# A change to a kernel

A Trainium2 kernel in Tile. Each change is traced through the code before it is run; then its result is given, and at the end why.

## The inputs

From the reference program:

~~~python
D_MODEL = 1024
BATCH = 1
SEQ = 512
DEPTH = 2
GRID_W = 64
HEAD_DIM = 64
NA_HEADS = D_MODEL // 128
NA_WIDTH = NA_HEADS * HEAD_DIM
NA_KH_MAX = 8
NA_KW = 16
GQA_HEADS = D_MODEL // 128
GQA_KV_HEADS = max(1, GQA_HEADS // 4)
GQA_WIDTH = GQA_HEADS * HEAD_DIM
GQA_KV_WIDTH = GQA_KV_HEADS * HEAD_DIM
Q_BLOCK = 128
ROPE_THETA = 10000.0
ROPE_AXIS_DIM = HEAD_DIM // 2
SG_WIDTH = D_MODEL // 2
SG_GROUPS = SG_WIDTH // HEAD_DIM
SG_CHUNK = 128
N_BRANCH = 3
LN_EPS = 1e-5
RMS_EPS = 1e-6
DEEPNORM_ALPHA = (2.0 * DEPTH) ** 0.25
DEEPNORM_BETA = (8.0 * DEPTH) ** -0.25
IN_SPLITS = (NA_WIDTH, NA_WIDTH, NA_WIDTH, NA_WIDTH,
             GQA_WIDTH, GQA_KV_WIDTH, GQA_KV_WIDTH, GQA_WIDTH,
             SG_WIDTH, SG_WIDTH, SG_WIDTH,
             N_BRANCH * D_MODEL)
IN_WIDTH = 4 * NA_WIDTH + 2 * GQA_WIDTH + 2 * GQA_KV_WIDTH + 3 * SG_WIDTH + N_BRANCH * D_MODEL
DEPTH_2 = 1
FOX_HEADS = 8
FOX_HEAD_DIM = 64
FOX_WIDTH = FOX_HEADS * FOX_HEAD_DIM
SSD_HEADS = 8
def setup_inputs(seed=0):
    out = dict(first_inputs(seed))
    for name, value in second_inputs(seed + 1).items():
        if name != "x":
            out[name + "_2"] = value
    return out
def setup_inputs(seed=0):
    import zlib
    import numpy as np
    out = dict(_drawn_inputs(seed))
    spreads = {}
    factors = {'b_in': 3.345,
     'na_rpb': 8.0,
     'q_norm_g': 8.0,
     'k_norm_g': 8.0,
     'sg_ln_g': 8.0,
     'sg_ln_b': 8.0,
     'sg_b': 8.0,
     'fox_f_bias_2': 2.712}
    for name, (base, spread) in spreads.items():
        noise = np.random.default_rng([zlib.crc32(name.encode()), seed]).standard_normal(out[name].shape)
        drawn = base * np.exp(spread * noise) if base else spread * noise
        out[name] = __import__('jax').numpy.asarray(drawn.astype(out[name].dtype))
    for name, factor in factors.items():
        out[name] = (out[name] * factor).astype(out[name].dtype)
    return out
~~~

## The kernel

This version passes the check below. Parts that the changes do not touch are left out, as marked.

~~~python
from collections import deque
from contextlib import ExitStack
import numpy as np
import concourse.bass as bass
import concourse.tile as tile
from concourse import mybir
F32 = mybir.dt.float32
F32R = mybir.dt.float32r
BF16 = mybir.dt.bfloat16
I32 = mybir.dt.int32
AF = mybir.ActivationFunctionType
ALU = mybir.AluOpType
AX = mybir.AxisListType
PSUM = bass.MemoryType.PSUM
DRAM = bass.MemoryType.DRAM
P = 128
S = 512
NEG = -1e30
LO = (0, 8, 24, 32)
class Net:
    def __init__(self, ctx, tc, a, out, dump=None, upto=99):
        self.tc, self.nc, self.a, self.out = tc, tc.nc, a, out
# ... lines 23 to 25 left out
        self.cp = ctx.enter_context(tc.tile_pool(name="const", bufs=1))
        self.sb = ctx.enter_context(tc.tile_pool(name="sb", bufs=1))
        self.wp = ctx.enter_context(tc.tile_pool(name="wp", bufs=4))
        self.sm = ctx.enter_context(tc.tile_pool(name="sm", bufs=6))
        self.ps = ctx.enter_context(tc.tile_pool(name="ps", bufs=1, space=PSUM))
        self.dr = ctx.enter_context(tc.tile_pool(name="dr", bufs=1, space=DRAM))
# ... lines 32 to 34 left out
    def nm(self, s):
        self.n += 1
        return f"{s}_{self.n}"
    def b2(self, dt=F32, shape=(P, 512)):
        return self.sb.tile(list(shape), dt, tag="b2", name=self.nm("b2"), bufs=NB2)
    def ld(self, shape=(P, 512)):
        return self.sb.tile(list(shape), F32, tag="ld", name=self.nm("ld"), bufs=NLD)
    def tmp(self, shape=(P, 512)):
        return self.sb.tile(list(shape), F32, tag="tmp", name=self.nm("tmp"), bufs=NTMP)
    def psum(self, tag, shape=(P, 512)):
        return self.ps.tile(list(shape), F32, tag=tag, name=self.nm("ps" + tag), bufs=PSB[tag])
    def small(self, w, dt=F32):
        return self.sm.tile([P, w], dt, tag=f"sm{w}", name=self.nm("sm"))
    def d(self, key, ap):
        if key in self.dump:
            self.nc.sync.dma_start(self.dump[key], ap)
    def load_w(self, src):
        nc, n = self.nc, src.shape[-1]
        hi = self.wp.tile([P, 1088], F32R, tag="whi", name=self.nm("wh"), bufs=NW)
        lo = self.wp.tile([P, 1088], F32R, tag="wlo", name=self.nm("wl"), bufs=NW)
        for o in range(0, min(n, 1024), 512):
            c = slice(o, n if o else min(n, 512))
            raw = self.wp.tile([P, 576], F32, tag="raw", name=self.nm("wr"), bufs=NR)[:, :c.stop - o]
            nc.sync.dma_start(raw, src[:, c])
            nc.scalar.copy(hi[:, c], raw)
            eng = nc.gpsimd if self.lo_gp[self.nlo % len(self.lo_gp)] else nc.vector
            eng.tensor_tensor(lo[:, c], raw, hi[:, c].bitcast(F32), op=ALU.subtract)
            self.nlo += 1
        return hi, lo
    def split(self, src, scale=None):
        nc = self.nc
        hi, lo = self.b2(F32R), self.b2(F32R)
        if scale is None:
            nc.scalar.copy(hi, src)
            nc.vector.tensor_tensor(lo, src, hi.bitcast(F32), op=ALU.subtract)
        else:
            nc.scalar.mul(hi, src, scale)
            nc.vector.scalar_tensor_tensor(lo, src, scale, hi.bitcast(F32), op0=ALU.mult, op1=ALU.subtract)
        return hi, lo
    def mm3(self, ps, ws, xs, first=True, last=True):
        n = len(ws)
        mm = self.nc.tensor.matmul
        for k, ((wh, wl), (xh, xl)) in enumerate(zip(ws, xs)):
            mm(ps, wh, xh, start=(first and k == 0), stop=False)
            mm(ps, wh, xl, start=False, stop=False)
            mm(ps, wl, xh, start=False, stop=(last and k == n - 1))
    def fm(self, src, w=None):
        hi, lo = w or self.load_w(src)
        ps = self.psum("mm")
        self.mm3(ps, [(hi[:, k * P:k * P + P], lo[:, k * P:k * P + P]) for k in range(8)],
                 [(self.xh[:, k], self.xl[:, k]) for k in range(8)])
        return ps
    def fm2(self, srcs):
        ws = [self.load_w(s) for s in srcs]
        pss = [self.psum("mm") for _ in srcs]
        for c in (slice(0, 256), slice(256, 512)):
            for (hi, lo), ps in zip(ws, pss):
                self.mm3(ps[:, c], [(hi[:, k * P:k * P + P], lo[:, k * P:k * P + P]) for k in range(8)],
                         [(self.xh[:, k, c], self.xl[:, k, c]) for k in range(8)])
        return pss
    def tm(self, srcs, use):
        for _ in self.jobs([self.tm_job(srcs, use)]):
            pass
    def jobs(self, js, ahead=2):
        held, i = deque(), 0
        for srcs, body in js:
            while i < len(js) and (not held or sum(len(js[k][0]) for k in range(i - len(held), i + 1)) <= ahead + 1):
                held.append([self.load_w(s) for s in js[i][0]])
                i += 1
            yield from body(held[0])
            held.popleft()
    def fm_job(self, src, use):
        def body(ws):
            hi, lo = ws[0]
            ps = self.psum("mm")
            xs = [(self.xh[:, k], self.xl[:, k]) for k in range(8)]
            ws = [(hi[:, k * P:k * P + P], lo[:, k * P:k * P + P]) for k in range(8)]
            for k in range(0, 8, 2):
                self.mm3(ps, ws[k:k + 2], xs[k:k + 2], k == 0, k == 6)
                if k == 6:
                    use(ps)
                yield
        return [src], body
    def tm_job(self, srcs, use):
        def body(un):
            m = 8 // len(srcs)
            n = srcs[0].shape[-1] // m
            ws = [(hi[:, k * n:k * n + n], lo[:, k * n:k * n + n]) for hi, lo in un for k in range(m)]
            for t in range(4):
                xs = [(self.xh[:, k, t * P:t * P + P], self.xl[:, k, t * P:t * P + P]) for k in range(8)]
                ps = self.psum("mm", (P, n))
                for k in range(0, 8, m):
                    self.mm3(ps, xs[k:k + m], ws[k:k + m], k == 0, k == 8 - m)
                    if k == 8 - m:
                        use(t, ps)
                    yield
        return srcs, body
    def fill(self, n=1, drain=False):
        while self.queue and (n > 0 or drain):
            try:
                next(self.queue[0])
                n -= 1
            except StopIteration:
                self.queue.popleft()
    def bc(self, off, n=512):
        t = self.ld()
        self.nc.sync.dma_start(t[:, :n], self.a["rows"][:, off:off + n].to_broadcast([P, n]))
        return t
    def row(self, name, n, part=0):
        return self.bc(self.a["roff"][name] + part, n)
    def col(self, name, i=0, n=1):
        o = self.a["coff"][name] + i
        return self.cols[:, o:o + n]
    def load_x(self, t):
        for i in range(2):
            self.nc.sync.dma_start(self.acc[2 * t + i], self.a["x"][t * P:t * P + P, i * 512:i * 512 + 512])
    def consts(self):
        nc, a, cp = self.nc, self.a, self.cp
        self.acc = [cp.tile([P, 512], F32, name=f"acc{i}") for i in range(8)]
        self.hd = self.dr.tile([S, 1024], F32, name="hd")
# ... lines 155 to 157 left out
        for _ in range(20):
            nc.tensor.matmul(self.psum("mm"), z[:, :P], z, start=True, stop=True)
        gb = [self.row("ln_in_" + n, 512, 512 * i) for i in range(2) for n in "gb"]
        self.ln_in = gb[::2], gb[1::2]
        self.ident = cp.tile([P, P], F32, name="ident")
        nc.sync.dma_start(self.ident, a["ident"])
        self.mhalf = cp.tile([P, 16], F32, name="mhalf")
        nc.vector.memset(self.mhalf, -0.5)
    def consts2(self):
        nc, a, cp = self.nc, self.a, self.cp
        nco = a["cols"].shape[1]
        self.cols = cp.tile([P, nco], F32, name="cols")
        nc.sync.dma_start(self.cols, a["cols"])
        self.hcols = cp.tile([P, nco], F32, name="hcols")
        nc.vector.tensor_scalar(self.hcols, self.cols, 0.5, None, op0=ALU.mult)
        self.ecols = cp.tile([P, 8], F32, name="ecols")
        for l in range(2):
            nc.vector.tensor_scalar(self.ecols[:, 4 * l:4 * l + 4], self.col(f"b{l}", 0, 4), 0.125, None, op0=ALU.mult)
        def bf(name, shape):
            st = self.ld(shape=(P, shape[1]))
            nc.sync.dma_start(st[:shape[0], :shape[1]], a[name])
            t = cp.tile(list(shape), BF16, name=name + "b")
            nc.vector.tensor_copy(t, st[:shape[0], :shape[1]])
            return t
        self.namask = cp.tile([P, 3, 32], F32, name="namask")
        nc.sync.dma_start(self.namask, a["namask"])
        self.causal = bf("causal", (P, P))
        self.causalT = bf("causalT", (P, 512))
        self.ones = cp.tile([P, 1], F32, name="ones")
        nc.vector.memset(self.ones, 1.0)
    def hcol(self, name, i=0, n=1):
        o = self.a["coff"][name] + i
        return self.hcols[:, o:o + n]
    def ln_tok(self, t, pre, g, b, alpha, add, keep, warm=0):
        nc = self.nc
        m = 4 if alpha is None else 2
        w = 1024 // m
        st = self.sm.tile([P, 4, 6], F32, tag="bnst", name=self.nm("bnst"))[:, :m]
        for i in range(m):
            nc.vector.bn_stats(st[:, i], pre[i * 2 // m][:, i * w % 512:i * w % 512 + w])
        mv = self.small(2)
        nc.vector.bn_aggr(mv, st)
        ve = self.small(1)
        nc.vector.tensor_scalar(ve, mv[:, 1:2], 1e-5, None, op0=ALU.add)
        rs = self.small(1)
        nc.gpsimd.tensor_tensor(rs, ve, self.mhalf[:, :1], op=ALU.pow)
        hs = []
        for i in range(2):
            h = self.b2()
            nc.vector.scalar_tensor_tensor(h, pre[i], mv[:, 0:1], g[i], op0=ALU.subtract, op1=ALU.mult)
            nc.vector.scalar_tensor_tensor(h, h, rs, b[i], op0=ALU.mult, op1=ALU.add)
            hs.append(h)
        if alpha is None:
            return hs
        for i in range(2):
# ... lines 213 to 218 left out
        for _ in range(warm):
            nc.tensor.matmul(self.psum("mm"), self.ident, hs[1], start=True, stop=True)
        for i in range(2):
            nc.scalar.mul(pre[i], hs[i], alpha)
            if add is not None:
                nc.gpsimd.tensor_tensor(pre[i], pre[i], add[i], op=ALU.add)
            if not keep:
                nc.sync.dma_start(self.hd[t * P:t * P + P, i * 512:i * 512 + 512], pre[i])
    def pre(self, t):
        return self.acc[2 * t:2 * t + 2]
    def load_h(self):
        for t in range(4):
            for i in range(2):
                self.nc.sync.dma_start(self.acc[2 * t + i], self.hd[t * P:t * P + P, i * 512:i * 512 + 512])
    def new_x(self):
        self.xh = self.sb.tile([P, 8, S], F32R, tag="xh", name=self.nm("xh"))
        self.xl = self.sb.tile([P, 8, S], F32R, tag="xl", name=self.nm("xl"))
    def rows2(self, name):
        return [self.row(name, 512, 512 * i) for i in range(2)]
    def softmax(self, src, mx, n, scale):
        nc = self.nc
        nm = self.small(1)
        nc.vector.tensor_scalar(nm, mx, -scale, None, op0=ALU.mult)
        e = self.b2()
        sm = self.small(1)
        nc.scalar.activation(e[:, :n], src, AF.Exp, bias=nm, scale=scale, accum_out=sm)
        r = self.small(1)
        nc.vector.reciprocal(r, sm)
        return e, r
    def weights_T(self, e, n):
        nc = self.nc
        pt = self.psum("t", (P, 4, P))
        for i in range(n):
            nc.tensor.transpose(pt[:, i], e[:, i * P:i * P + P], self.ident)
        pe = self.b2(shape=(P, 4, P))
        nc.scalar.copy(pe[:, :n], pt[:, :n])
        return pe
    def heads_q(self, src, scale=1.0):
        nc, out = self.nc, []
        for s in range(2):
            r, o = slice(64 * s, 64 * s + 64), slice(64 - 64 * s, 128 - 64 * s)
            q = self.b2(F32R)
            nc.scalar.mul(q[r], src[r], scale)
            nc.vector.scalar_tensor_tensor(q[o], src[r], scale, q[r].bitcast(F32), op0=ALU.mult, op1=ALU.subtract)
            out.append(q)
        return out
    def heads_k(self, src):
        nc, out = self.nc, []
        for s in range(2):
            r, o = slice(64 * s, 64 * s + 64), slice(64 - 64 * s, 128 - 64 * s)
            k, lo = self.b2(F32R), self.b2(F32R)
            nc.scalar.copy(k[r], src[r])
            nc.scalar.copy(k[o], src[r])
            nc.vector.tensor_tensor(lo[r], src[r], k[r].bitcast(F32), op=ALU.subtract)
            nc.scalar.copy(lo[o], lo[r].bitcast(F32))
            out.append((k, lo))
        return out
    def z_gate(self, bias_name, bi, out):
        nc = self.nc
        def use(ps):
            t = self.tmp()
            nc.scalar.activation(t, ps, AF.Tanh, bias=self.hcol(bias_name, bi), scale=0.5)
            nc.scalar.activation(out, ps, AF.Identity, bias=self.col(bias_name, bi))
            nc.vector.scalar_tensor_tensor(out, t, 1.0, out, op0=ALU.add, op1=ALU.mult)
        return use
    def gqa(self, l, zs):
# ... lines 285 to 302 left out
        add = self.rows2("b_out0") if l == 0 else None
        def kv(t, ps):
            nc.vector.tensor_tensor(k4[:, t], ps[:, :P], bk[:, :P], op=ALU.add)
            v, pv = vs[t // 2][:, t % 2], ps[:, P:256].rearrange("p (g d) -> p g d", g=2)
            nc.scalar.copy(v[:, ::3], pv)
            nc.vector.tensor_tensor(v[:, 1:3], pv, v[:, ::3].bitcast(F32), op=ALU.subtract)
        def qq(c):
            def use(t, ps):
                nc.vector.tensor_tensor(q4[t][:, c * 256:c * 256 + 256], ps, bq[:, c * 256:c * 256 + 256], op=ALU.add)
            return use
# ... lines 313 to 330 left out
        def norm_rope(u, tc_, ts_, split):
# ... lines 332 to 341 left out
            A, B = self.b2(shape=sh), self.b2(shape=sh)
# ... lines 343 to 345 left out
            if split == "k":
                A, B = (x.rearrange("p t g d -> p (t g) d") for x in (A, B))
# ... lines 348 to 363 left out
        def rot(t):
            return norm_rope(q4[t].rearrange("p (h d) -> p h d", d=64),
                             tabs[0][:, t, None].to_broadcast([P, 8, 64]), tabs[0][:, 4 + t, None].to_broadcast([P, 8, 64]), "q")
# ... lines 367 to 391 left out
        def weights(i):
            t, h = steps[i]
            ps = self.psum("s")
            q = qT[h // 4][:, (h % 4) * P:(h % 4) * P + P]
            g = h // 4
            nc.tensor.matmul(ps, q, kT[g][0], start=True, stop=False)
            nc.tensor.matmul(ps, q, kT[g][1], start=False, stop=True)
            mx = self.small(1)
            nc.vector.reduce_max(mx, ps, axis=AX.X)
            e, r = self.softmax(ps, mx, 512, 0.125)
            nc.gpsimd.tensor_scalar(e, e, r, None, op0=ALU.mult)
            return e
        def turn(i):
            pt = self.psum("t", (P, 2, 2, P))
            for k in range(2):
                for s in range(2):
                    o = (2 * (i % 2) + k) * P
                    nc.tensor.transpose(pt[:, k, s], es[i - i % 2 + s][:, o:o + P], self.ident)
            hi, lo = (self.b2(F32R, (P, 2, 2 * P)) for _ in range(2))
            pt = pt.rearrange("p k s q -> p k (s q)")
            nc.scalar.copy(hi, pt)
            nc.vector.tensor_tensor(lo, pt, hi.bitcast(F32), op=ALU.subtract)
            return hi, lo
        def values(i):
            g, (hi, lo), cols = steps[i][1] // 4, pes.pop(i), po[:, steps[i][1] // 4]
            for k in range(2):
                v, n = vs[i % 2][:, k, 2 * g:2 * g + 2].rearrange("p x d -> p (x d)"), 2 * (i % 2) + k
                nc.tensor.matmul(cols, v, hi[:, k], start=(n == 0), stop=False)
                nc.tensor.matmul(cols, v, lo[:, k], start=False, stop=(n == 3))
        def gate(t, i):
            y = self.b2(shape=(P, 2, P))
            for g in range(2):
                r, o = slice(64 * g, 64 * g + 64), slice(64 - 64 * g, 128 - 64 * g)
                yr = y[r].rearrange("p s q -> p (s q)")
                nc.scalar.copy(yr, po[o, g])
                nc.vector.scalar_tensor_tensor(yr, po[r, g], self.col(f"gvb{l}")[r], yr, op0=ALU.add, op1=ALU.add)
            for s in range(2):
                z = zs[i + s][:, t * P:t * P + P]
                nc.gpsimd.tensor_tensor(z, y[:, s], z, op=ALU.mult)
# ... lines 431 to 457 left out
        def sgv(t, ps):
            if not rows:
                rows.extend(self.row(f"sg{l}", 512, 512 * i) for i in range(3))
            vb, vg, vo = rows
            nc.vector.tensor_tensor(sv[t], ps, vb, op=ALU.add)
            st, mv, ve, rs = self.small(6), self.small(2), self.small(1), self.small(1)
            nc.vector.bn_stats(st, sv[t])
            nc.vector.bn_aggr(mv, st)
            nc.vector.tensor_scalar(ve, mv[:, 1:2], 1e-5, None, op0=ALU.add)
            nc.gpsimd.tensor_tensor(rs, ve, self.mhalf[:, :1], op=ALU.pow)
            nc.vector.scalar_tensor_tensor(sv[t], sv[t], mv[:, 0:1], vg, op0=ALU.subtract, op1=ALU.mult)
            nc.vector.scalar_tensor_tensor(sv[t], sv[t], rs, vo, op0=ALU.mult, op1=ALU.add)
        def nav(t, ps):
            v = self.tmp()
            nc.scalar.copy(v, ps)
            nc.sync.dma_start(vd[t * P:t * P + P], v)
        def ug(gp):
            def use(ps):
                nc.vector.scalar_tensor_tensor(uz[gp], ps, self.col(f"b{l}", 26 + gp), uz[gp], op0=ALU.add, op1=ALU.mult)
            return use
# ... lines 478 to 506 left out
    def na(self, l, vd):
# ... lines 508 to 510 left out
        def qj(hp):
            def use(ps):
                qf = self.tmp()
                nc.scalar.activation(qf.rearrange("p (j r c) -> p r j c", j=4, r=8), ps.rearrange("p (r j c) -> p r j c", j=4, r=8),
                                     AF.Identity, bias=self.ecols[:, 4 * l + hp:4 * l + hp + 1], scale=0.125)
                qs[hp] = self.heads_q(qf)
            return self.fm_job(fm[hp], use)
        def kj(hp):
            def use(ps):
                kf = self.tmp()
                nc.scalar.activation(kf.rearrange("p (c r) -> p r c", r=8), ps.rearrange("p (r c) -> p r c", r=8),
                                     AF.Identity, bias=self.col(f"b{l}", 4 + hp))
                kzs[hp] = self.heads_k(kf)
            return self.fm_job(fm[4 + hp], use)
        def zj(hp):
            def use(ps):
                ys[hp] = self.b2()
                self.z_gate(f"b{l}", 12 + hp, ys[hp])(ps)
            return self.fm_job(fm[8 + hp], use)
# ... lines 530 to 536 left out
        def load(hp):
# ... lines 538 to 545 left out
            for s in range(2):
                t = self.ld(shape=(P, 48, 8))
                nc.sync.dma_start(t, a[f"rpb{l}"][2 * hp + s])
                bts[hp].append(t)
        def bias(i):
            if i == len(steps):
                return
            hp, j = steps[i]
            if j == 2:
                bms[i] = bms[i - 1]
                return
            bms[i] = self.b2(shape=(P, 2, 32, 8))
            x0 = (16, 8, 8, 0)[j]
            for s in range(2):
                nc.gpsimd.tensor_tensor(bms[i][:, s], bts[hp][s][:, x0:x0 + 32],
                                        self.namask[:, (0, 1, 1, 2)[j], :, None].to_broadcast([P, 32, 8]), op=ALU.add)
# ... lines 562 to 616 left out
    def merge(self, *args, **kw):
        out = []
        for _ in self.merge_gen(out, *args, **kw):
            pass
        return out
# ... lines 622 to 626 left out
        def gj(dt):
            return self.gate_job(ts, dt, r, gates, bname, b0, self.tmp)
# ... lines 629 to 652 left out
    def gate_job(self, ts, dt, r, gates, bname, b0, buf):
        def use(ps):
            ts[dt] = buf()
            self.nc.scalar.activation(ts[dt], ps, AF.Tanh, bias=self.hcol(bname, b0 + 8 * r + dt), scale=0.5)
        return self.fm_job(gates(8 * r + dt), use)
    def proj_res_ln(self, groups, scale, g, b, alpha, add, keep=False, last=False, ln=True):
        nc = self.nc
        def put(t, ps, off, n):
            hv = self.pre(t)[off // 512][:, off % 512:off % 512 + n]
            nc.vector.scalar_tensor_tensor(hv, ps, scale, hv, op0=ALU.mult, op1=ALU.add)
        def unit(s, n):
            hi, lo = self.load_w(s)
            return [(hi[:, k * n:k * n + n], lo[:, k * n:k * n + n]) for k in range(s.shape[-1] // n)]
        def part(t, xs):
            return [(h[:, t * P:t * P + P], l[:, t * P:t * P + P]) for h, l in xs]
# ... lines 668 to 692 left out
    def layer1(self, l):
        nc, a = self.nc, self.a
        fm, wbr = a[f"w1fm{l}"], a[f"wbr{l}"]
        def merge(f, *args, **k):
            return f(*args, wbr, lambda i: fm[24 + i], f"b{l}", 38, **k)
        def step():
            if l or ready:
                next(self.prep, None)
        vd = self.dr.tile([S, 512], F32, name=f"vd{l}")
# ... lines 702 to 719 left out
        alpha, add = (2.0 ** 0.5, self.rows2("b_out1")) if l == 0 else (2.0 ** 0.25, None)
# ... lines 721 to 726 left out
    def fdt(self, fd):
        nc, a = self.nc, self.a
        ps = self.psum("t")
        R = slice(0, 40)
# ... lines 731 to 743 left out
        D, CS, DT = self.b2(), self.b2(), self.b2()
        nc.vector.memset(D, 0.0)
        F, T = slice(0, 8), slice(32, 40)
# ... lines 747 to 755 left out
        self.csd = self.dr.tile([40, 512], F32, name="csd")
# ... lines 757 to 762 left out
        cc = self.sb.tile([P, 4, 48], F32, tag="cc", name="cc")
        nc.vector.tensor_copy(cc, pc)
        self.cc = cc
        yield
    def bcast_row(self, out, r):
        self.nc.sync.dma_start(out, self.csd[r:r + 1].to_broadcast([out.shape[0], 512]))
    def fox(self, xb, zz, step):
# ... lines 770 to 772 left out
        fd = self.b2(shape=(P, 4, 5, 8))
        nc.gpsimd.memset(fd, 0.0)
        def vv(c):
            def use(t, ps):
                nc.scalar.copy(v[t][:, c * 256:c * 256 + 256], ps[:, :256])
                if c:
                    nc.vector.tensor_copy(fd[:, t, ::4], ps[:, 256:].rearrange("p (g h) -> p g h", g=2))
            return use
        def qj(hp):
            def use(ps):
                q[hp] = self.heads_q(ps, 0.125)
            return self.fm_job(fm[hp], use)
        def kj(hp):
            def use(ps):
                kz[hp] = self.heads_k(ps)
            return self.fm_job(fm[4 + hp], use)
        def xj(i):
            def use(ps):
                z = self.conv(ps, lambda k: self.hcol("cw", 5 * i + k), 4, self.hcol("cw", 5 * i + 4))
                t = self.tmp()
                nc.scalar.activation(t, z, AF.Tanh)
                nc.vector.scalar_tensor_tensor(z, t, 1.0, z, op0=ALU.add, op1=ALU.mult)
                xb[i] = z
            return self.fm_job(fm[12 + i], use)
        js = [self.tm_job([a[f"w2tm{c}"][0, 0], a[f"w2tm{c}"][0, 1]], vv(c)) for c in (1, 0)] + [qj(0), kj(0)]
        def zj(i):
            def use(ps):
                z = zz[i] = self.b2()
                t = self.tmp()
                nc.scalar.activation(t, ps, AF.Tanh, scale=0.5)
                nc.vector.scalar_tensor_tensor(z, t, 1.0, ps, op0=ALU.add, op1=ALU.mult)
            return self.fm_job(fm[8 + i], use)
        def uj(F):
            return self.fm_job(fm[18 + F], lambda ps: self.s5_in(F, ps))
# ... lines 807 to 818 left out
        def sums(hp):
            cks[hp] = []
            for s in range(2):
                c, m = self.b2(), self.b2()
                self.bcast_row(c, 2 * hp + s)
                nc.gpsimd.tensor_tensor(m.rearrange("p (t q) -> p t q", t=4), c.rearrange("p (t q) -> p t q", t=4),
                                        self.causal[:, None].to_broadcast([P, 4, P]), op=ALU.subtract)
                cks[hp].append((c, m))
        sums(0)
        self.fill(4)
        def weights(hp, t):
# ... lines 830 to 833 left out
            for s in range(2):
                qt, (kh, kl) = q[hp][s][:, t * P:t * P + P], kz[hp][s]
                nc.tensor.matmul(pss[s][:, :nn], qt, kh[:, :nn], start=True, stop=False)
                nc.tensor.matmul(pss[s][:, :nn], qt, kl[:, :nn], start=False, stop=True)
            mx, nm, sm, r = (self.small(2) for _ in range(4))
            for s in range(2):
                c, m = cks[hp][s]
                nc.vector.tensor_tensor_reduce(out=es[s][:, :n], in0=pss[s][:, :n], in1=m[:, :n], op0=ALU.subtract, op1=ALU.max,
                                               scale=1.0, scalar=-3e38, accum_out=mx[:, s:s + 1])
                if t < 3:
                    nc.gpsimd.tensor_copy(m[:, n - P:n], c[:, n - P:n])
            cq = self.cc[:, t, 2 * hp:2 * hp + 2]
            nc.vector.scalar_tensor_tensor(nm, mx, -1.0, cq, op0=ALU.mult, op1=ALU.subtract)
            nc.vector.tensor_tensor(nm, nm, cq, op=ALU.add)
            for s in range(2):
                nc.scalar.activation(es[s][:, :n], es[s][:, :n], AF.Exp, bias=nm[:, s:s + 1], accum_out=sm[:, s:s + 1])
            nc.vector.reciprocal(r, sm)
            for s in range(2):
                nc.vector.tensor_scalar(es[s][:, :n], es[s][:, :n], r[:, s:s + 1], None, op0=ALU.mult)
# ... lines 853 to 883 left out
                                                 start=(k == 0), stop=(k == t + i - 1))
                    nc.scalar.copy(ys[hp][:, t * P - P:t * P + P], po.rearrange("p i q -> p (i q)"))
                if t == 3:
                    self.d(f"fox_{hp}", ys[hp])
            self.fill(1)
            step(1)
        while xb[5] is None:
            self.fill(1)
        return ys
    def conv(self, ps, col, k, bias):
        nc = self.nc
        acc = self.b2()
        nc.scalar.activation(acc, ps, AF.Identity, bias=bias, scale=col(k - 1))
        for d in range(1, k):
            nc.vector.scalar_tensor_tensor(acc[:, d:], ps[:, :S - d], col(k - 1 - d), acc[:, d:], op0=ALU.mult, op1=ALU.add)
        return acc
    def ssd(self, xb, zz, step):
        nc, a = self.nc, self.a
        fm = a["w2fm"]
        xs, bm, cm = xb[:4], xb[4], xb[5]
        pl = self.psum("s", (P, 4, 8))
        nc.tensor.matmul(pl, self.ident[:, 127:128].to_broadcast([P, P]), self.cc[:, :, 32:40], start=True, stop=True)
        tot = self.sm.tile([P, 4, 8], F32, tag="tot", name="tot", bufs=1)
        nc.scalar.activation(tot, pl, AF.Exp)
        de = self.sm.tile([P, 4, 8], F32, tag="de", name="de", bufs=1)
        nc.vector.tensor_tensor(de, pl, self.cc[:, :, 32:40], op=ALU.subtract)
        nc.scalar.activation(de, de, AF.Exp)
        ncs = self.sm.tile([P, 4, 8], F32, tag="ncs", name="ncs", bufs=1)
        nc.vector.tensor_scalar(ncs, self.cc[:, :, 32:40], -1.0, None, op0=ALU.mult)
        pt = self.psum("t")
        for c in range(4):
            nc.tensor.transpose(pt[:, c * P:c * P + P], bm[:, c * P:c * P + P], self.ident)
        bt = self.b2()
        nc.scalar.copy(bt, pt)
        xdt, st, xes = [], [], []
        def state(c):
            xe, pst = xes[c], self.psum("s", (P, 4, 64))
            for g in range(2):
                nc.tensor.matmul(pst[64 * g:64 * g + 64], bt[:, c * P + 64 * g:c * P + 64 * g + 64], xe[:, 4 * g:4 * g + 4],
                                 start=True, stop=True)
            z = self.sb.tile([P, 4, 64], F32, tag="st", name=self.nm("st"), bufs=3)
            if c == 0:
                nc.vector.tensor_copy(z, pst)
            else:
                for g in range(2):
                    r = slice(64 * g, 64 * g + 64)
                    nc.vector.tensor_tensor(z[r], st[-1][r], tot[r, c, 4 * g:4 * g + 4, None].to_broadcast([64, 4, 64]), op=ALU.mult)
                nc.vector.tensor_tensor(z, z, pst, op=ALU.add)
            st.append(z)
        for c in range(4):
            pt = self.psum("t")
            for f in range(4):
                nc.tensor.transpose(pt[:, f * P:f * P + P], xs[f][:, c * P:c * P + P], self.ident)
            xd = self.b2(shape=(P, 8, 64))
            nc.vector.tensor_tensor(xd, pt.rearrange("p (h d) -> p h d", d=64), self.cc[:, c, 40:48, None].to_broadcast([P, 8, 64]), op=ALU.mult)
            xdt.append(xd)
            self.fill(1)
            step(1)
            if c < 3:
                xes.append(self.b2(shape=(P, 8, 64)))
                nc.gpsimd.tensor_tensor(xes[c], xd, de[:, c, :, None].to_broadcast([P, 8, 64]), op=ALU.mult)
            if c:
                state(c - 1)
                self.fill(1)
        def sums(j):
            out = [self.b2() for _ in range(3)]
            for s in range(2):
                self.bcast_row(out[s], 32 + 2 * j + s)
                nc.gpsimd.tensor_tensor(out[s], out[s], self.causalT, op=ALU.add)
                self.bcast_row(out[2][64 * s:64 * s + 64], 32 + 2 * j + s)
            return out
        nxt = sums(0)
        cmz = []
        for g in range(2):
            z = self.b2()
            nc.gpsimd.memset(z[64 - 64 * g:128 - 64 * g], 0.0)
            nc.vector.tensor_copy(z[64 * g:64 * g + 64], cm[64 * g:64 * g + 64])
            cmz.append(z)
        ms, mts, cbs = [], {}, {}
        def decay(j):
            nonlocal nxt
            g = j // 2
            if j % 2 == 0:
                cbs[g] = self.psum("s")
                for c in range(4):
                    nc.tensor.matmul(cbs[g][:, c * P:c * P + P], bm[:, c * P:c * P + P], cmz[g][:, c * P:c * P + P], start=True, stop=True)
            *pbs, e = nxt
            nxt = sums(j + 1) if j < 3 else None
            for s in range(2):
                h = 2 * j + s
                m = pbs[s]
                for c in range(4):
                    nc.scalar.activation(m[:, c * P:c * P + P], m[:, c * P:c * P + P], AF.Exp, bias=ncs[:, c, h:h + 1])
                nc.vector.tensor_tensor(m, m, cbs[g], op=ALU.mult)
                self.fill(1)
                step(1)
            nc.scalar.activation(e, e, AF.Exp)
            mts[j] = pbs, e
        decay(0)
        for j in range(4):
            if j < 3:
                decay(j + 1)
            g, (mt, e) = j // 2, mts.pop(j)
            pd = self.psum("t")
            for c in range(4):
                for s in range(2):
                    h = 2 * j + s
                    nc.tensor.matmul(pd[64 * s:64 * s + 64, c * P:c * P + P], xdt[c][:, h], mt[s][:, c * P:c * P + P], start=True, stop=True)
            po = self.psum("t")
            for c in range(1, 4):
                for s in range(2):
                    hh = (2 * j + s) % 4
                    nc.tensor.matmul(po[64 * s:64 * s + 64, c * P:c * P + P], st[c - 1][:, hh], cmz[g][:, c * P:c * P + P],
                                     start=True, stop=True)
            y = self.b2()
            nc.vector.scalar_tensor_tensor(y, xs[j], self.col("dskip", j), pd, op0=ALU.mult, op1=ALU.add)
            self.fill(1)
            step(1)
            nc.vector.tensor_tensor(e[:, P:], po[:, P:], e[:, P:], op=ALU.mult)
            nc.vector.tensor_tensor(y[:, P:], y[:, P:], e[:, P:], op=ALU.add)
            while zz[j] is None:
# ... lines 1005 to 1008 left out
        for g in range(2):
# ... lines 1010 to 1016 left out
            for t in range(4):
                nc.tensor.matmul(pr[:, t:t + 1], sq[0][:, t * P:t * P + P], self.ones[:, :1], start=True, stop=True)
            r = self.small(4)
            nc.vector.tensor_scalar(r, pr, 1.0 / 256, 4e-5, op0=ALU.mult, op1=ALU.add)
            r2 = self.small(4)
            nc.gpsimd.tensor_tensor(r2, r, self.mhalf[:, :4], op=ALU.pow)
            self.fill(3)
            pb = self.psum("t")
            for t in range(4):
                nc.tensor.matmul(pb[:, t * P:t * P + P], r2[:, t:t + 1].to_broadcast([P, P]), self.ident, start=True, stop=True)
            for j in range(2):
                y = ms[2 * g + j]
# ... lines 1029 to 1032 left out
    def s5_params(self):
        nc, a = self.nc, self.a
        W = 272
# ... lines 1036 to 1039 left out
        def new():
            return self.b2()[:, :W]
        v = nc.vector
        lre = new()
        v.tensor_scalar(lre, ar, -1e-4, None, op0=ALU.min)
        def exp(x, out):
            n, r, q = new(), new(), new()
            ov = new()
            v.tensor_scalar(ov, x, 89.0, None, op0=ALU.is_ge)
            v.tensor_scalar(r, x, -104.0, 88.7, op0=ALU.max, op1=ALU.min)
            v.tensor_scalar(n, r, 1.4426950408889634, MAGIC, op0=ALU.mult, op1=ALU.add)
            v.tensor_scalar(n, n, -MAGIC, None, op0=ALU.add)
# ... lines 1052 to 1060 left out
            n1, n2 = (self.b2(I32)[:, :W] for _ in range(2))
            v.tensor_scalar(r, n, -64.0, 64.0, op0=ALU.max, op1=ALU.min)
            v.tensor_tensor(n, n, r, op=ALU.subtract)
            v.tensor_scalar(n1, r, 127.0, 8388608.0, op0=ALU.add, op1=ALU.mult)
# ... lines 1065 to 1067 left out
            v.tensor_tensor(q, q, n2.bitcast(F32), op=ALU.mult)
            v.tensor_scalar(ov, ov, 3.0e38, None, op0=ALU.mult)
            v.scalar_tensor_tensor(out, ov, 3.0e38, q, op0=ALU.mult, op1=ALU.add)
        step = new()
        yield from exp(ls, step)
# ... lines 1073 to 1082 left out
        for c in (6.28125, 0.00193500518798828125, 3.0199159819567529e-07):
            v.scalar_tensor_tensor(arg, n, -c, arg, op0=ALU.mult, op1=ALU.add)
        v.tensor_scalar(arg, arg, PI, -PI, op0=ALU.min, op1=ALU.max)
        sn, cs = new(), new()
        yield
        nc.scalar.activation(cs, arg, AF.Sin, scale=0.5)
        nc.scalar.activation(sn, arg, AF.Sin)
        v.tensor_tensor(cs, cs, cs, op=ALU.mult)
        v.tensor_scalar(cs, cs, -2.0, 1.0, op0=ALU.mult, op1=ALU.add)
        self.magb = self.cp.tile([P, 16], F32, name="magb")
# ... lines 1093 to 1096 left out
        for k in range(9):
# ... lines 1098 to 1101 left out
            n1, n3 = (self.sm.tile([P, 16], F32, tag="cw", name=self.nm("cw"), bufs=16) for _ in range(2))
            n2 = self.sm.tile([P, 16], F32, tag="cn", name=self.nm("cn"), bufs=2)
# ... lines 1104 to 1132 left out
        self.tabd = self.dr.tile([4, 2, P, 512], F32, name="tabd")
# ... lines 1134 to 1151 left out
        def cmul(eng, o, x, y, neg=False):
            u1, u2 = (self.tmp(shape=(P, 16, 16)) for _ in range(2))
            eng.tensor_tensor(u1, x[0], y[0], op=ALU.mult)
            eng.tensor_tensor(u2, x[1], y[1], op=ALU.mult)
            eng.tensor_tensor(o[0], u1, u2, op=(ALU.subtract, ALU.add)[neg])
            u1, u2 = (self.tmp(shape=(P, 16, 16)) for _ in range(2))
            eng.tensor_tensor(u1, x[0], y[1], op=ALU.mult)
            eng.tensor_tensor(u2, x[1], y[0], op=ALU.mult)
            eng.tensor_tensor(o[1], u1, u2, op=(ALU.add, ALU.subtract)[neg])
# ... lines 1161 to 1167 left out
        self.lbd = self.dr.tile([4, 4, P, 256], F32, name="lbd")
# ... lines 1169 to 1198 left out
        self.cbd = self.dr.tile([4, 2, P, 512], F32, name="cbd")
        self.dbd = self.dr.tile([4, 4, P, P], F32, name="dbd")
# ... lines 1201 to 1203 left out
        def spread(out, src, F):
            g.tensor_tensor(out, src[:, 4 * F:4 * F + 4, None].to_broadcast([P, 4, 2, 16]), par.to_broadcast([P, 4, 2, 16]), op=ALU.mult)
# ... lines 1206 to 1234 left out
        self.usd = self.dr.tile([4, P, 512], F32, name="usd")
        self.ysd = self.dr.tile([4, P, 512], F32, name="ysd")
    def s5_in(self, F, pu):
        nc = self.nc
        u = self.b2()
        nc.scalar.copy(u.rearrange("p (j b) -> p b j", j=BT), pu.rearrange("p (b j) -> p b j", j=BT))
        nc.sync.dma_start(self.usd[F], u)
        ub = self.b2(shape=(P, 4, P))
        src = self.usd[F].rearrange("(i r) (j b) -> j r i b", r=32, j=BT)
        for j in range(BT):
            nc.sync.dma_start(ub[32 * j:32 * j + 32], src[j])
        self.ub[F] = ub
    def s5(self, gys, tags):
# ... lines 1248 to 1251 left out
        def load(F):
            w = [self.b2(shape=(P, 2, 256)) for _ in range(2)]
            for h in range(2):
                nc.sync.dma_start(w[h], self.lbd[F, 2 * h:2 * h + 2].rearrange("i p n -> p i n"))
            tb = [self.ld(B4) for _ in range(2)]
            for i in range(2):
                nc.sync.dma_start(tb[i].rearrange("p i t -> p (i t)"), self.tabd[F, i])
            return w, tb
        def load2(F):
            ce = [self.ld(B4) for _ in range(2)]
            for i in range(2):
                nc.sync.dma_start(ce[i].rearrange("p i t -> p (i t)"), self.cbd[F, i])
            db = self.ld(B4)
            nc.sync.dma_start(db, self.dbd[F].rearrange("i p n -> p i n"))
            return ce, db
        def close(F):
            yn = backs.pop(F)
            nat = yn.rearrange("p (j b) -> p b j", j=BT)
            hi, lo = self.b2(F32R), self.b2(F32R)
            h3, l3 = (x.rearrange("p (b j) -> p b j", j=BT) for x in (hi, lo))
            nc.scalar.mul(h3, nat, 0.5)
            v.scalar_tensor_tensor(l3, nat, 0.5, h3.bitcast(F32), op0=ALU.mult, op1=ALU.subtract)
            gys.append((hi, lo))
        w, tb = load(0)
        yield
        for F in range(4):
# ... lines 1278 to 1316 left out
            for i in range(4):
                q = slice(i * P, i * P + P)
                nc.tensor.matmul(py[:, q], db[:, i], ub[:, i], start=True, stop=False)
                for k, z in enumerate((zr, zi)):
                    nc.tensor.matmul(py[:, i * P + 1:i * P + P], ce[k][:, i], z[:, i, 0:P - 1], start=False, stop=(k == 1))
# ... lines 1322 to 1326 left out
            yield
            nc.scalar.activation(t, t, AF.Tanh, scale=0.7978845608028654)
            v.scalar_tensor_tensor(y, t, 1.0, y, op0=ALU.add, op1=ALU.mult)
            dst = self.ysd[F].rearrange("(i r) (j b) -> j r i b", r=32, j=BT)
# ... lines 1331 to 1339 left out
    def glu(self, gys):
# ... lines 1341 to 1343 left out
        for dp in range(2):
            hi, lo = self.load_w(a["wglu"][dp])
            for dd in range(2):
# ... lines 1347 to 1349 left out
                t, t2 = self.tmp(), self.b2()
                nc.scalar.activation(t, pp, AF.Tanh, bias=self.hcol("bglu", f), scale=0.5)
                v.scalar_tensor_tensor(t2, t, 1.0, gys[f][1].bitcast(F32), op0=ALU.add, op1=ALU.mult)
                v.scalar_tensor_tensor(t, t, 1.0, gys[f][0].bitcast(F32), op0=ALU.add, op1=ALU.mult)
# ... lines 1354 to 1357 left out
    def block2(self):
# ... lines 1359 to 1363 left out
        def step(n):
            due[0] += n
            while due[0] >= 1:
                due[0] -= 1
                next(s5, None)
        def merge(r, ys, n=0.0, **k):
            out = []
            for _ in self.merge_gen(out, r, ys, a["wbr2"], lambda i: a["w2fm"][22 + i], "bg", 0, **k):
                step(n)
            return out
# ... lines 1374 to 1376 left out
        yb = self.ssd(xb, zz, lambda n: step(RS))
        self.fill(drain=True)
        tags[:] = "s", "t"
        merge(0, ya, RM, first=True, ts=ts)
        merge(1, yb, RM)
        for _ in s5:
            pass
        self.lo_gp = (0,)
        m = merge(2, self.glu(gys), last=True)
        self.load_h()
        g, b = self.rows2("ln1_g"), self.rows2("ln1_b")
        self.new_x()
        wo = a["wout2"]
        self.proj_res_ln([(m, 512, 512 * c, [wo[c, u] for u in range(4)]) for c in range(2)],
                         0.5, g, b, 2.0 ** 0.25, None, keep=True)
        if "h2" in self.dump:
            for i in range(2):
# ... lines 1394 to 1396 left out
        for half in range(2):
# ... lines 1398 to 1408 left out
            def cut(w):
                return [w[:, k:min(k + 1024, w.shape[1])] for k in range(0, w.shape[1], 1024)]
            groups = [(acts, 512, 512 * c, cut(a["wdown"][2 * half + c])) for c in range(2 - half)]
            if half:
                groups += [(acts, 256, 512 + 256 * c, cut(a["wdown1"][c])) for c in range(2)]
                g, b = self.rows2("ln2_g"), self.rows2("ln2_b")
                self.proj_res_ln(groups, 1.0, g, b, None, None, last=True)
            else:
                self.proj_res_ln(groups, 1.0, None, None, None, None, ln=False)
NB2 = 43
NLD = 7
NTMP = 3
NW = 4
NR = 6
PSB = {"mm": 3, "s": 2, "t": 2, "v": 1}
RF = 0.5
RS = 0.5
RM = 0.5
BT = 4
MAGIC = 12582912.0
PI = 3.1415925
def build(tc, a, out, dump=None, upto=99):
    with ExitStack() as ctx:
        n = Net(ctx, tc, a, out, dump, upto)
        n.consts()
        for l in range(2):
            if upto > l:
                n.layer1(l)
        if upto > 2:
            n.block2()
def _fm(w):
    k, f = w.shape
    return np.ascontiguousarray(w.reshape(k // P, P, f // P, P).transpose(2, 1, 0, 3)).reshape(f // P, P, k)
def _pair(w):
    k, f = w.shape
    return np.ascontiguousarray(w.reshape(k // P, P, f // 256, 256).transpose(2, 1, 0, 3)).reshape(f // 256, P, k * 2)
def _tm(w, n=256):
    k, f = w.shape
    return np.ascontiguousarray(w.reshape(2, k // 256, P, f // n, n).transpose(3, 0, 2, 1, 4)).reshape(f // n, 2, P, k * n // 256)
def _wide(w):
    f = w.shape[1] // 512
    return np.ascontiguousarray(w.reshape(4, 2, P, f, 512).transpose(3, 0, 2, 1, 4)).reshape(f, 4, P, 1024)
def _constants():
    c = {"ident": np.eye(P, dtype=np.float32)}
    t = np.arange(S)
    freqs = np.float32(10000.0) ** (-np.arange(0, 32, 2, dtype=np.float32) / np.float32(32))
    ang = np.concatenate([(t // 64).astype(np.float32)[:, None] * freqs, (t % 64).astype(np.float32)[:, None] * freqs], -1)
    cs, sn = np.cos(ang).astype(np.float32), np.sin(ang).astype(np.float32)
    c["rope"] = np.ascontiguousarray(np.concatenate([np.stack([cs, cs], -1).reshape(S, 64), np.stack([sn, -sn], -1).reshape(S, 64)]))
    m = np.zeros((P, 3, 32), np.float32)
    for i, j in enumerate((0, 1, 3)):
        for cc in range(16):
            q = 16 * j + cc
            st = min(max(q - 8, 0), 48)
            k = LO[j] + np.arange(32)
            m[cc::16, i, (k < st) | (k >= st + 16)] = NEG
    c["namask"] = m
    q = np.arange(P)
    c["causal"] = np.where(q[None, :] > q[:, None], np.float32(NEG), np.float32(0)).astype(np.float32)
    c["causalT"] = np.ascontiguousarray(np.tile(c["causal"].T, (1, 4)))
    r = np.ones((P, S), np.float32)
    r[32:40, ::P] = 0
    c["rst"] = r
    return c
def _rpb_index():
    r, cc = np.arange(P) // 16, np.arange(P) % 16
    kr, x = np.arange(8), np.arange(48)
    ro = kr[None, None, :] - r[:, None, None] + 7
    co = np.clip(x[None, :, None] - 16 - cc[:, None, None] + 15, 0, 30)
    return (ro * 31 + co).reshape(-1)
def prepare(i):
    i = {k: np.asarray(v) for k, v in i.items()}
    a = dict(_constants())
    cols, coff, rows, roff = [], {}, [], {}
    def addc(name, arr):
        coff[name] = sum(x.shape[1] for x in cols)
        cols.append(arr)
    def addr(name, arr):
        roff[name] = sum(x.size for x in rows)
        rows.append(arr.reshape(-1))
    a["x"] = np.ascontiguousarray(i["x"].reshape(S, 1024))
    addr("ln_in_g", i["ln_in_g"])
    addr("ln_in_b", i["ln_in_b"])
    idx = _rpb_index()
    pairs = np.arange(512).reshape(2, 4, 64).transpose(1, 0, 2).reshape(-1)
    for l in range(2):
        w, b = i["w_in"][l], i["b_in"][l]
# ... lines 1496 to 1507 left out
        addr(f"lnp_b{l}", i["ln_post_b"][l])
        a[f"sgw{l}"] = np.ascontiguousarray(i["sg_w"][l].transpose(2, 0, 1))
        a[f"sgb{l}"] = np.ascontiguousarray(i["sg_b"][l].reshape(4, 2, P).transpose(1, 0, 2))
        a[f"rpb{l}"] = np.ascontiguousarray(i["na_rpb"][l].reshape(8, 15 * 31)[:, idx]).reshape(8, P, 48, 8)
        a[f"wbr{l}"] = np.stack([_pair(x) for x in (i["w_br_a"][l], i["w_br_b"][l][pairs], i["w_br_c"][l])])
        a[f"wout{l}"] = _wide(i["w_out"][l])
# ... lines 1514 to 1517 left out
    def at(pairs):
        c = np.zeros((P, 1), np.float32)
        for p, v in pairs:
            c[p:p + v.size, 0] = v.reshape(-1)
        return c
# ... lines 1523 to 1532 left out
    addc("fw", fw.reshape(4, 44, P).transpose(2, 1, 0).reshape(P, 176))
    addc("par2", (np.arange(P)[:, None] // 64 == np.arange(2)[None]).astype(np.float32))
    addc("eye32", (np.arange(P)[:, None] % 32 == np.arange(32)[None]).astype(np.float32))
    addc("par", (np.arange(P)[:, None] // 16 % 2 == np.arange(2)[None]).astype(np.float32))
    def s5p(v):
        r1 = np.repeat(v.reshape(4, 8, 1, 64), 16, axis=2).transpose(1, 2, 0, 3).reshape(P, 256)
        return np.concatenate([r1, v.reshape(16, P).T], 1)
# ... lines 1540 to 1548 left out
    wd = i["ffn_w_down_2"][0].reshape(2, 11, P, 2, 512)
    a["wdown"] = np.ascontiguousarray(wd.transpose(0, 3, 2, 1, 4)).reshape(4, P, 5632)[:3]
    wd = wd[1, :, :, 1].reshape(11, P, 2, 256)
    a["wdown1"] = np.ascontiguousarray(wd.transpose(2, 1, 0, 3)).reshape(2, P, 2816)
    for n in ("ln1_g", "ln1_b", "ln2_g", "ln2_b"):
        addr(n, i[n + "_2"])
    a["cols"] = np.ascontiguousarray(np.concatenate(cols, 1))
    a["rows"] = np.concatenate(rows)[None]
    return a, coff, roff
def kernel(**inputs):
    import concourse.bacc as bacc
    from concourse.bass_utils import run_bass_kernel_spmd
    arrays, coff, roff = prepare(inputs)
    nc = bacc.Bacc("TRN2", target_bir_lowering=False, num_devices=1, dynamic_dma_scratch_size=1024)
    a = {k: nc.dram_tensor("in_" + k, v.shape, F32, kind="ExternalInput").ap() for k, v in arrays.items()}
    a["coff"], a["roff"] = coff, roff
    out = nc.dram_tensor("out", (S, 1024), F32, kind="ExternalOutput").ap()
    with tile.TileContext(nc) as tc:
        build(tc, a, out)
    r = run_bass_kernel_spmd(nc, [{"in_" + k: v for k, v in arrays.items()}], core_ids=[0])
    return r.results[0]["out"].reshape(1, S, 1024)
~~~

## The check

Each version is built for the chip and then run in the instruction-level simulator with its race detector on. The run must end, and the outputs must be finite and agree with the reference within bounds. A version can fail by a data race, a semaphore race, a deadlock, NaN or inf, wrong values, a read of memory that it has not written, or a refusal by the build. The simulator fills memory that was never written with NaN and refuses most reads of bytes that still belong to an earlier tile. Tile gives a tile its slot at its first write; tiles of one tag take their slots in the order in which the code first writes them, while other ready work may be reordered; a deadlock over slots is found when the kernel is built.

## Change 1, to the kernel above

~~~diff
--- before.py
+++ after.py
@@ -182,7 +182,7 @@
         self.namask = cp.tile([P, 3, 32], F32, name="namask")
         nc.sync.dma_start(self.namask, a["namask"])
         self.causal = bf("causal", (P, P))
-        self.causalT = bf("causalT", (P, 512))
+        self.keepT = bf("keepT", (P, 512))
         self.ones = cp.tile([P, 1], F32, name="ones")
         nc.vector.memset(self.ones, 1.0)
     def hcol(self, name, i=0, n=1):
@@ -908,8 +908,6 @@
         de = self.sm.tile([P, 4, 8], F32, tag="de", name="de", bufs=1)
         nc.vector.tensor_tensor(de, pl, self.cc[:, :, 32:40], op=ALU.subtract)
         nc.scalar.activation(de, de, AF.Exp)
-        ncs = self.sm.tile([P, 4, 8], F32, tag="ncs", name="ncs", bufs=1)
-        nc.vector.tensor_scalar(ncs, self.cc[:, :, 32:40], -1.0, None, op0=ALU.mult)
         pt = self.psum("t")
         for c in range(4):
             nc.tensor.transpose(pt[:, c * P:c * P + P], bm[:, c * P:c * P + P], self.ident)
@@ -949,7 +947,6 @@
             out = [self.b2() for _ in range(3)]
             for s in range(2):
                 self.bcast_row(out[s], 32 + 2 * j + s)
-                nc.gpsimd.tensor_tensor(out[s], out[s], self.causalT, op=ALU.add)
                 self.bcast_row(out[2][64 * s:64 * s + 64], 32 + 2 * j + s)
             return out
         nxt = sums(0)
@@ -964,16 +961,19 @@
             nonlocal nxt
             g = j // 2
             if j % 2 == 0:
-                cbs[g] = self.psum("s")
+                cb = self.psum("s")
                 for c in range(4):
-                    nc.tensor.matmul(cbs[g][:, c * P:c * P + P], bm[:, c * P:c * P + P], cmz[g][:, c * P:c * P + P], start=True, stop=True)
+                    nc.tensor.matmul(cb[:, c * P:c * P + P], bm[:, c * P:c * P + P], cmz[g][:, c * P:c * P + P], start=True, stop=True)
+                cbs[g] = self.b2()
+                nc.vector.tensor_tensor(cbs[g], cb, self.keepT, op=ALU.mult)
             *pbs, e = nxt
             nxt = sums(j + 1) if j < 3 else None
             for s in range(2):
                 h = 2 * j + s
                 m = pbs[s]
                 for c in range(4):
-                    nc.scalar.activation(m[:, c * P:c * P + P], m[:, c * P:c * P + P], AF.Exp, bias=ncs[:, c, h:h + 1])
+                    nc.scalar.activation(m[:, c * P:c * P + P], m[:, c * P:c * P + P], AF.Relu, bias=self.cc[:, c, 32 + h:33 + h], scale=-1.0)
+                nc.scalar.activation(m, m, AF.Exp, scale=-1.0)
                 nc.vector.tensor_tensor(m, m, cbs[g], op=ALU.mult)
                 self.fill(1)
                 step(1)
@@ -1465,7 +1465,7 @@
     c["namask"] = m
     q = np.arange(P)
     c["causal"] = np.where(q[None, :] > q[:, None], np.float32(NEG), np.float32(0)).astype(np.float32)
-    c["causalT"] = np.ascontiguousarray(np.tile(c["causal"].T, (1, 4)))
+    c["keepT"] = np.ascontiguousarray(np.tile((c["causal"].T == 0).astype(np.float32), (1, 4)))
     r = np.ones((P, S), np.float32)
     r[32:40, ::P] = 0
     c["rst"] = r
~~~

### Trace

1. The hunks in order.
 - `consts2`: the constant tile `causalT` (BF16, [128, 512], pool `cp`) becomes `keepT`, with the same shape and dtype.
 - `ssd` head: `ncs` ([P,4,8], pool `sm`, one slot of its own tag) and its VectorE writer are removed.
 - `sums(j)`: the GpSimd add of the mask onto `out[s]` is removed. The DMAs into `out[0..2]` stay.
 - `decay(j)`, even j: the matmuls write a local PSUM tile `cb` (tag `s`). A new `b2` tile `cbs[g]` receives `cb * keepT`.
 - `decay(j)`, loop: each of four ACTIVATEs per head changes from Exp with bias `ncs` to Relu with bias `self.cc[:, c, 32 + h:33 + h]` and scale -1. One full-width Exp with scale -1 follows.
 - `_constants`: the host array `causalT` becomes `keepT`, holding 0/1.

2. Names. `bf("keepT", (P, 512))` reads `a["keepT"]`. `prepare` starts with `a = dict(_constants())`, and `kernel` makes a DRAM tensor for every key, so the input exists. The printed readers of `self.causalT` and `ncs` are exactly the lines the diff removes. `fox` uses `self.causal`, which keeps both its array and its tile. Parts of `fox` and `ssd` are left out, and a reader there cannot be excluded, but nothing printed points to one.

3. Orientation of the mask. `causal[a, b]` is NEG where b > a, and its transpose is NEG at [p, q] where p > q. `(c["causal"].T == 0)` is therefore 1 for q >= p and 0 for p > q. Row 0 is all ones. Row 127 has a single one at column 127. Tiling (1, 4) gives 512 columns, one block per chunk. BF16 holds 0 and 1 exactly. The staging copy `st[:128, :512]` fits an `ld` tile.

4. Algebra. The old value is exp(cs_q + mask - cs_p), with cs_q from `bcast_row(out[s], 32 + 2 * j + s)` and cs_p from `cc[:, c, 32 + h]`. The new value is exp(-relu(-cs_q + cs_p)). For q >= p this equals the old value only if cs_p >= cs_q. Is the sum non-increasing? `de` is exp(cs_end - cs_p), and `tot` is exp(cs_end), both used as decays of an SSD state. The reset row `r[32:40, ::P] = 0` restarts the sum at each chunk. The lines of `fdt` that build the sum are partly left out. The decay role requires a negative coefficient times a positive step, so the sum falls within a chunk. Under that reading the Relu is inactive on kept elements.

5. Trial numbers for chunk 1, head 3 (j = 1, s = 1): p = 5 with cs = -2, q = 9 with cs = -3.5. Relu(3.5 - 2) = 1.5, exp(-1.5), and the old result was exp(-3.5 + 2), the same. Diagonal: Relu(0) = 0, giving 1. Masked, p = 9 and q = 5: Relu(2 - 3.5) = 0, exp gives 1, and then the product with `cbs[g]`, which is 0 there. No inf can arise because the exponent is never positive. The old form needed the -1e30 mask to avoid overflow; the new one does not.

6. Is the masked product really zero? `cb` is a finite matmul result on all 512 columns: the four matmuls c = 0..3 cover columns 0–511, each with `start=True` and no accumulation. Finite times 0 is 0. The inputs `cmz[g]` have both halves written, by memset and by copy. No NaN enters.

7. Bias slices. h runs 0, 1, ..., 7, and `32 + h:33 + h` runs from 32:33 to 39:40, inside the 48 columns. The dt values begin at 40 and are not touched. `self.cc` is written in `fdt` before `ssd`, whose earlier lines already read it. The Trainium skill's page "ScalarE: Activation LUTs" gives out = func(scale * in + bias), so scale -1 negates only the row value and not the bias, which matches the sign used in step 4.

8. Activation tables. Relu is listed on the same page as present in every set, and Exp follows with its set loaded by the compiler. Interleaving the two costs no correctness.

9. Operand legality. The new `tensor_tensor(cbs[g], cb, self.keepT)` runs on VectorE with one PSUM input, one SBUF input and an fp32 SBUF output. The skill's "PSUM — Partial Sum Buffer" allows one PSUM tensor input to a VectorE instruction. Both operands start at partition 0. The later `m * cbs[g]` now has two SBUF inputs, both starting at partition 0, so the different-quadrant hazard does not apply.

10. Ordering. `m` is filled by DMA, changed in place by four ACTIVATEs on separate 128-column blocks, read whole by the Exp, then read by VectorE. Each is a tracked dependency on a pool tile, and Tile emits the waits, also between instructions of one engine. Dropping the GpSimd add leaves DMA to ACT directly on `m`. `out[2]` was never masked, and its Exp is unchanged.

11. PSUM slots. Tag `s` has two slots. Before, `cbs[0]` held one through `decay(1)`, while `step` could run `s5` work. Now `cb` is released after one VectorE multiply. Pressure on tag `s` falls, so this direction cannot create a new PSUM cycle.

12. SBUF slots of `b2`, 43 in number. Does one more live tile close a cycle? `cbs[0]` is first written in `decay(0)`, before `sums(1)`, and last read in `decay(1)`. `cbs[1]` is first written in `decay(2)`, after that last read. At most one is thus held beyond the old count for most of the time. In `decay(1)` the live tiles of `ssd` are:
 - `mts[0]` 3, `nxt` 3 and `sums(2)` 3;
 - `xdt` 4, `xs` 4, `bm` 1 and `cmz` 2;
 - `cbs[0]` 1.
 That is 21. Around them stand up to 4 `zz`, giving 25. The rest comes from `s5`: `ub`, two `w`, working tiles and pairs in `gys`. Tiles prefilled for the merge may add to it, but parts of `block2` and much of `s5` are left out.

13. The total in step 12 cannot be formed. The 18 slots beyond 25 must hold the `s5` state, perhaps 10 to 14 tiles, so the margin may be small. A cycle needs every slot held by a tile whose last reader comes after the waiting write. No printed line shows this state. The risk stays open but not established.

14. Space. `keepT` replaces `causalT` byte for byte, `ncs` goes away, and `cbs` uses existing `b2` slots. SBUF does not grow.

15. Weighing. Values agree under a falling cumulative sum, names and operands are in order, and PSUM pressure drops. The riskiest new access is the multiply into `cbs[g]`. Its data side is closed by the four `start=True` matmuls covering all of `cb`, and its slot side is only bounded by the reuse between `decay(1)` and `decay(2)`. The forecast is a pass, with a slot deadlock on `b2` as the main alternative.

Verdict before the run: it passes the check (chance of passing: 70 in 100).

### Result

The version passed the check. It also gave the right result on a Trainium2 chip.

## Why change 1 passed

A near version produced NaN or inf:

~~~text
NonfiniteError: dt.float32@b2_3126_13976_set:[[512, 128], [1, 128]]_acted has 387 nonfinite elements, 2.362060546875%
~~~

From that version to this one:

~~~diff
--- before.py
+++ after.py
@@ -909,6 +909,4 @@
         nc.vector.tensor_tensor(de, pl, self.cc[:, :, 32:40], op=ALU.subtract)
         nc.scalar.activation(de, de, AF.Exp)
-        ncs = self.sm.tile([P, 4, 8], F32, tag="ncs", name="ncs", bufs=1)
-        nc.vector.tensor_scalar(ncs, self.cc[:, :, 32:40], -1.0, None, op0=ALU.mult)
         pt = self.psum("t")
         for c in range(4):
@@ -975,6 +973,7 @@
                 m = pbs[s]
                 for c in range(4):
-                    nc.scalar.activation(m[:, c * P:c * P + P], m[:, c * P:c * P + P], AF.Exp, bias=ncs[:, c, h:h + 1])
-                nc.vector.scalar_tensor_tensor(m, m, 3.0e38, cbs[g], op0=ALU.min, op1=ALU.mult)
+                    nc.scalar.activation(m[:, c * P:c * P + P], m[:, c * P:c * P + P], AF.Relu, bias=self.cc[:, c, 32 + h:33 + h], scale=-1.0)
+                nc.scalar.activation(m, m, AF.Exp, scale=-1.0)
+                nc.vector.tensor_tensor(m, m, cbs[g], op=ALU.mult)
                 self.fill(1)
                 step(1)
~~~

The weak place is the half with p > q, which is no longer masked before the Exp. With the `causalT` add gone, the plain exponent there is cs_q - cs_p, which is positive when the sum falls, and Exp of it can overflow.

The changed code keeps it bounded. `AF.Relu` with `bias=self.cc[:, c, 32 + h:33 + h], scale=-1.0` gives max(cs_p - cs_q, 0), and `AF.Exp, scale=-1.0` then yields at most 1. `keepT` in `cbs[g]` zeroes the masked part: 1 times 0, never inf times 0. On kept elements the Relu is inactive if the sum falls within a chunk. The lines forming the sum are partly left out, but both passes agree.

The near version ran Exp straight on the difference with bias `ncs` and clamped afterwards with `op0=ALU.min` at 3.0e38. Its message names an `_acted` value, an activation result, of 128 partitions by 128 columns: 387 of 16384 is 2.362%. That fits one chunk's Exp, before the clamp could act. The message does not name the instruction, but those Exps are the only activations that the diff replaces. The deciding rule comes from the message: the simulator refuses a nonfinite activation result even if a later instruction would bound it. Whether the clamped form is right on the chip was not run. The version shown here was right on the chip.

The trace in hindsight. Step 5 decided it: "the exponent is never positive", so Exp is at most 1 and the zero of `keepT` multiplies a finite number. The recounts hold: 9 + 4 + 4 + 1 + 2 + 1 = 21, plus 4 is 25, and 43 - 25 leaves 18.

Step 4 inferred the falling sum from the decay role, since those `fdt` lines are partly left out; the agreeing values support it. Step 13 guessed "perhaps 10 to 14 tiles" for `s5`. The pass settles its doubt: the added `b2` tile closes no slot cycle. Step 15 put the main risk on the write of `cbs[g]`, while the near version shows it was the unmasked Exp that step 5 had closed.

To carry over. When an additive mask before Exp becomes a 0/1 multiply after it, check that the exponent is bounded before the Exp on the masked elements too; a clamp after the Exp comes too late for this check.
